# A change to a kernel

A Trainium2 kernel in Tile for eight cores. Each change is traced through the code before it is run; then its result is given, and at the end why.

## The inputs

From the reference program:

~~~python
D_MODEL = 1024
BATCH = 1
SEQ = 512
DEPTH = 1
D_RNN = D_MODEL
RNN_BLOCKS = 16
RNN_BLOCK_W = D_RNN // RNN_BLOCKS
CONV_W = 4
LRU_C = 8.0
HEAD_DIM = 64
N_Q_HEADS = D_MODEL // HEAD_DIM
N_KV_HEADS = 4
GQA_GROUP = N_Q_HEADS // N_KV_HEADS
WINDOW = 128
ATTN_BLOCK = WINDOW
ROPE_THETA = 10000.0
Q_W = N_Q_HEADS * HEAD_DIM
KV_W = N_KV_HEADS * HEAD_DIM
D_FF = 4 * D_MODEL
PLE_DIM = 256
NORM_EPS = 1e-6
IN_WIDTHS = [D_RNN, D_RNN, Q_W, KV_W, KV_W, D_MODEL, D_MODEL]
IN_TOTAL = int(sum(IN_WIDTHS))
SPLIT_IDX = [int(v) for v in np.cumsum(IN_WIDTHS)[:-1]]
kernel_name = 'hybrid_rglru_swa_sink_gated_block'
_drawn_inputs = setup_float32
def setup_float32(seed: int = 0) -> dict:
    key = jax.random.key(0)
    ks = jax.random.split(key, 24)
    f32 = jnp.float32
    L = DEPTH
    def nrm(k, shape, scale):
        return jax.random.normal(k, shape, f32) * scale
    u = jax.random.uniform(ks[10], (L, D_RNN), f32, minval=0.9, maxval=0.999)
    s_a = u ** (1.0 / LRU_C)
    lru_lambda = jnp.log(s_a) - jnp.log1p(-s_a)
    return {
        'x': nrm(ks[0], (BATCH, SEQ, D_MODEL), 1.0),
        'p': nrm(ks[1], (DEPTH, BATCH, SEQ, PLE_DIM), 1.0),
        'g_mix': 1.0 + nrm(ks[2], (L, D_MODEL), 0.02),
        'w_in': nrm(ks[3], (L, D_MODEL, IN_TOTAL), D_MODEL ** -0.5),
        'conv_w': nrm(ks[4], (L, CONV_W, D_RNN), CONV_W ** -0.5),
        'conv_b': nrm(ks[5], (L, D_RNN), 0.01),
        'w_rg': nrm(ks[6], (L, RNN_BLOCKS, RNN_BLOCK_W, RNN_BLOCK_W), RNN_BLOCK_W ** -0.5),
        'b_rg': nrm(ks[7], (L, D_RNN), 0.01),
        'w_ig': nrm(ks[8], (L, RNN_BLOCKS, RNN_BLOCK_W, RNN_BLOCK_W), RNN_BLOCK_W ** -0.5),
        'b_ig': nrm(ks[9], (L, D_RNN), 0.01),
        'lru_lambda': lru_lambda,
        'w_rnn_proj': nrm(ks[11], (L, D_RNN, D_MODEL), D_RNN ** -0.5),
        'q_gain': 1.0 + nrm(ks[12], (L, HEAD_DIM), 0.02),
        'k_gain': 1.0 + nrm(ks[13], (L, HEAD_DIM), 0.02),
        'sinks': nrm(ks[14], (L, N_Q_HEADS), 0.5),
        'w_attn_proj': nrm(ks[15], (L, Q_W, D_MODEL), Q_W ** -0.5),
        'w_out': nrm(ks[16], (L, D_MODEL, D_MODEL), D_MODEL ** -0.5),
        'g_mlp': 1.0 + nrm(ks[17], (L, D_MODEL), 0.02),
        'w_up': nrm(ks[18], (L, D_MODEL, D_FF), D_MODEL ** -0.5),
        'w_down': nrm(ks[19], (L, D_FF, D_MODEL), D_FF ** -0.5),
        'g_ple': 1.0 + nrm(ks[20], (L, D_MODEL), 0.02),
        'w_ple_gate': nrm(ks[21], (L, D_MODEL, D_MODEL), D_MODEL ** -0.5),
        'w_ple_proj': nrm(ks[22], (L, PLE_DIM, D_MODEL), PLE_DIM ** -0.5),
    }
def setup_float32(seed=0):
    import zlib
    import numpy as np
    out = dict(_drawn_inputs(seed))
    spreads = {}
    factors = {'g_mix': 7.687,
     'conv_b': 9.256,
     'b_rg': 57.987,
     'b_ig': 51.896,
     'q_gain': 8.0,
     'k_gain': 8.0,
     'sinks': 64.0,
     'g_mlp': 17.072,
     'g_ple': 200.0,
     'w_ple_gate': 29.144,
     'p': 8.0,
     'w_ple_proj': 8.0}
    for name, (base, spread) in spreads.items():
        noise = np.random.default_rng([zlib.crc32(name.encode()), seed]).standard_normal(out[name].shape)
        drawn = base * np.exp(spread * noise) if base else spread * noise
        out[name] = __import__('jax').numpy.asarray(drawn.astype(out[name].dtype))
    for name, factor in factors.items():
        out[name] = (out[name] * factor).astype(out[name].dtype)
    return out
def setup_inputs():
    return {k: jnp.asarray(v).astype(jnp.bfloat16) for k, v in setup_float32(0).items()}
~~~

## The kernel

This version passes the check below.

~~~python
import numpy as np
import concourse.bass as bass
import concourse.tile as tile
from concourse import mybir
from concourse.masks import make_identity
AF = mybir.ActivationFunctionType
ALU = mybir.AluOpType
AX = mybir.AxisListType
BF = mybir.dt.bfloat16
F32 = mybir.dt.float32
ALL = ("core_a", "core_b", "hbm")
GROUPS = [list(range(8))]
EPS = 1e-6
NEG = -1e30
def input_shard_spec():
    return {
        "x": (None, ALL, None),
        "conv_w": (None, None, ALL),
        "conv_b": (None, ALL),
        "w_rg": (None, ALL, None, None),
        "b_rg": (None, ALL),
        "w_ig": (None, ALL, None, None),
        "b_ig": (None, ALL),
        "lru_lambda": (None, ALL),
        "w_rnn_proj": (None, None, ALL),
        "sinks": (None, ALL),
        "w_attn_proj": (None, None, ALL),
        "w_out": (None, None, ALL),
        "g_mlp": (None, ALL),
        "w_up": (None, None, ALL),
        "w_down": (None, ALL, None),
        "g_ple": (None, ALL),
        "w_ple_gate": (None, None, ALL),
        "w_ple_proj": (None, None, ALL),
    }
def _tables():
    inv = 10000.0 ** (-np.arange(0, 64, 2, dtype=np.float32) / np.float32(64))
    ang = np.arange(512, dtype=np.float32)[:, None] * inv[None, :].astype(np.float32)
    c, s = np.cos(ang).astype(np.float32), np.sin(ang).astype(np.float32)
    both = np.stack([c.reshape(4, 128, 32), s.reshape(4, 128, 32)], 0)
    return np.ascontiguousarray(both.transpose(2, 0, 1, 3).reshape(128, 256))
def kernel(tc, ins, outs):
    nc = tc.nc
    out = outs[0]
    V, S, G, T = nc.vector, nc.scalar, nc.gpsimd, nc.tensor
    ET = mybir.EngineType
    table = nc.inline_tensor(_tables())
    with (
        tc.tile_pool(name="w", bufs=1) as wp,
        tc.tile_pool(name="ex", bufs=1) as xp,
        tc.tile_pool(name="sb", bufs=1) as sp,
        tc.tile_pool(name="tmp", bufs=2) as tp,
        tc.tile_pool(name="ps", bufs=1, space=bass.MemoryType.PSUM) as pp,
    ):
        ring = [1]
        def bank(name, b, shape=(128, 512), dt=F32):
            return pp.tile(list(shape), dt, name=name, tag=f"b{b}", bufs=1)
        def mm(name, shape=(128, 512), dt=F32):
            ring[0] += 1
            return bank(name, ring[0] % 6, shape, dt)
        def tps(name, shape=(128, 1024)):
            return pp.tile(list(shape), BF, name=name, tag="tp", bufs=2)
        def sb(name, shape, dt=F32):
            return sp.tile(list(shape), dt, name=name)
        xh = [xp.tile([128, 4, 8, 64], BF, name=f"xh{c}") for c in range(2)]
        xo = xp.tile([64, 8, 128], BF, name="xo")
        CH = ((0, 128), (128, 256), (256, 512))
        u_all, m_all, h_all = ([xp.tile([128, 8, hi - lo], BF, name=f"{n}_all{c}") for c, (lo, hi) in enumerate(CH)]
                               for n in "umh")
        o_all = [xp.tile([128, 8, 256], BF, name=f"o_all{c}") for c in range(2)]
        s1_all = [xp.tile([128, 8, 2], F32, name=f"s1_all{c}") for c in range(2)]
        d_all = [xp.tile([128, 8, 128], BF, name=f"d_all{t}") for t in range(4)]
        x2_all = [xp.tile([128, 8, 128], BF, name=f"x2_all{t}") for t in range(4)]
        s2_all = [xp.tile([128, 8, 1], F32, name=f"s2_all{t}") for t in range(4)]
        y_all = [xp.tile([128, 8, 128], BF, name=f"y_all{t}") for t in range(4)]
        shared = xh + [xo] + u_all + o_all + m_all + h_all + s1_all + d_all + x2_all + s2_all + y_all
        xs = sb("xs", (128, 512), BF)
        gmb = sb("gmb", (128, 512), BF)
        nc.sync.dma_start(out=xs[:], in_=ins["x"][0].rearrange("t (h c) -> h t c", h=2))
        nc.sync.dma_start(out=gmb[:], in_=ins["g_mix"][0].rearrange("(h c) -> h c", h=2).unsqueeze(1).broadcast_to([2, 64, 512]))
        pid = nc.scalar.partition_id()
        w_in = ins["w_in"][0]
        def cols(dst, start, n, eng):
            eng.dma_start(out=dst, in_=w_in[:, bass.ds(start, n)].rearrange("(k p) f -> p k f", p=128))
        wx, wg, wga, wgb = (wp.tile([128, 8, 128], BF, name=n) for n in ("wx", "wg", "wga", "wgb"))
        wqkv = wp.tile([128, 8, 256], BF, name="wqkv")
        cols(wx[:], pid * 128, 128, nc.scalar)
        cols(wqkv[:, :, 0:128], pid * 128 + 2048, 128, nc.scalar)
        wkv = w_in[:, 3072:3584].rearrange("(k p) (a f) -> p k a f", p=128, a=2)
        gain = sb("gain", (128, 2, 64), BF)
        nc.sync.dma_start(out=gain[:, 0, :], in_=ins["q_gain"][0:1, :].broadcast_to([128, 64]))
        nc.sync.dma_start(out=gain[:, 1, :], in_=ins["k_gain"][0:1, :].broadcast_to([128, 64]))
        tab = sb("tab", (128, 2, 4, 32))
        nc.sync.dma_start(out=tab[:].rearrange("p a t d -> p (a t d)"), in_=table[:, :])
        vec = sb("vec", (8, 128), BF)
        vec2 = sb("vec2", (2, 128), BF)
        wgs = sb("wgs", (128, 2, 64), BF)
        sink_b = sb("sink_b", (128, 2), BF)
        xt = sb("xt", (64, 8, 128), BF)
        idb = sb("idb", (128, 128), BF)
        onec = sb("onec", (128, 1))
        pm = sb("pm", (128, 2, 64))
        mhalf = sb("mhalf", (128, 6))
        zero = sb("zero", (128, 128), BF)
        v_sb = sb("v_sb", (128, 4, 65), BF)
        V.memset(zero[:], 0.0)
        epsc = sb("epsc", (128, 1))
        V.memset(epsc[:], EPS)
        V.memset(mhalf[:], -0.5)
        V.memset(onec[:], 1.0)
        oneb = sb("oneb", (128, 1), BF)
        V.memset(oneb[:], 1.0)
        one8 = sb("one8", (128, 8))
        V.memset(one8[:], 1.0)
        V.memset(v_sb[:, :, 64:65], 1.0)
        with tc.collective(
            replica_groups=GROUPS, sems=len(shared), shared_outs=[a[:] for a in shared]
        ) as cc, tc.manual_schedule(engines={ET.PE, ET.Activation, ET.DVE, ET.Pool, ET.SP}):
            sem = dict(zip([a.name for a in shared], cc.sems))
            def exchange(dst, src, **pattern):
                inc = cc.remote_dma_broadcast_einops(dst[:], src, remote_sem=sem[dst.name], **pattern)
                cc.wait_inc(sem[dst.name], inc, acquire=[dst[:]])
            def gather(dst, src):
                exchange(dst, src, repeat="R p f -> S p R f")
            def a2a(dst, src):
                exchange(dst, src, rearrange="R p S f -> S p R f")
            make_identity(nc, idb[:])
            for i, n in enumerate(("conv_b", "b_rg", "b_ig", "lru_lambda")):
                G.dma_start(out=vec[i:i + 1, :], in_=ins[n][0:1, :])
            G.dma_start(out=vec[4:8, :], in_=ins["conv_w"][0])
            G.dma_start(out=wgs[:, 0, :], in_=ins["w_rg"][0].rearrange("b i j -> (b i) j"))
            G.dma_start(out=wgs[:, 1, :], in_=ins["w_ig"][0].rearrange("b i j -> (b i) j"))
            G.dma_start(out=sink_b[:], in_=ins["sinks"][0:1, :].broadcast_to([128, 2]))
            dum = sb("dum", (128, 1))
            S.activation(dum[:], onec[:], AF.Sqrt)
            wps = bank("warm", 5)
            def spin(n):
                w = wps
                for i in range(n):
                    T.matmul(w[:, 0:128], zero[:], zero[:], start=True, stop=True)
            ssx = sb("ssx", (128, 1))
            jx = tp.tile([128, 512], BF, name="jx", bufs=1)
            V.tensor_tensor_reduce(out=jx[:], in0=xs[:], in1=xs[:], scale=1.0, scalar=0.0,
                                   op0=ALU.mult, op1=ALU.add, accum_out=ssx[:])
            for h in range(2):
                hs = slice(64 * h, 64 * h + 64)
                V.tensor_copy(pm[hs, :, :], idb[hs, hs].unsqueeze(1).broadcast_to([64, 2, 64]))
            sxp = bank("sxp", 0, (128, 1))
            spin(12)
            T.matmul(sxp[:], pm[:].rearrange("p a b -> p (a b)"), ssx[:], start=True, stop=True)
            rx = sb("rx", (128, 1))
            S.activation(rx[:], sxp[:], AF.Sqrt, scale=1.0 / 1024, bias=epsc[:])
            V.reciprocal(rx[:], rx[:])
            spin(9)
            hx = sb("hx", (128, 512), BF)
            hxT = [sb(f"hxT{c}", (128, 4, 64), BF) for c in range(2)]
            for c in range(2):
                cs = slice(256 * c, 256 * c + 256)
                V.scalar_tensor_tensor(out=hx[:, cs], in0=xs[:, cs], scalar=rx[:], in1=gmb[:, cs],
                                       op0=ALU.mult, op1=ALU.mult)
            for c in range(2):
                hps = tps(f"hps{c}", (128, 256))
                for j in range(2):
                    T.transpose(hps[:, 128 * j:128 * j + 128], hx[:, 256 * c + 128 * j:256 * c + 128 * j + 128], idb[:])
                V.tensor_copy(hxT[c][:].rearrange("p a b -> p (a b)"), hps[:])
                exchange(xh[c], hxT[c][:], repeat="R p c t -> S p c R t")
            G.memset(wqkv[0:1, 0, 128:129], 0.0)
            pid2 = nc.sync.partition_id()
            for a in range(2):
                nc.sync.dma_start(out=wqkv[:, :, 128 + 64 * a:192 + 64 * a],
                                  in_=wkv[:, :, a, bass.ds((pid2 // 2) * 64, 64)])
            cols(wg[:], pid2 * 128 + 1024, 128, nc.sync)
            cols(wga[:], pid2 * 128 + 3584, 128, nc.sync)
            cols(wgb[:], pid2 * 128 + 4608, 128, nc.sync)
            nc.sync.dma_start(out=xt[:].rearrange("p s f -> p (s f)"), in_=ins["x"][0])
            for i, n in enumerate(("g_mlp", "g_ple")):
                nc.sync.dma_start(out=vec2[i:i + 1, :], in_=ins[n][0:1, :])
            p_sb = sb("p_sb", (128, 4, 256), BF)
            nc.sync.dma_start(out=p_sb[:], in_=ins["p"][0, 0].rearrange("(t p) f -> p t f", p=128))
            def load_w(name, key, n, k=8):
                w = wp.tile([128, k, n], BF, name=name)
                nc.sync.dma_start(out=w[:], in_=ins[key][0].rearrange("(k p) f -> p k f", p=128))
                return w
            wpp = load_w("wpp", "w_ple_proj", 128, 2)
            wrp = load_w("wrp", "w_rnn_proj", 128)
            wap = load_w("wap", "w_attn_proj", 128)
            wo = load_w("wo", "w_out", 128)
            wu = load_w("wu", "w_up", 512)
            wd = wp.tile([128, 4, 1024], BF, name="wd")
            wd_in = ins["w_down"][0].rearrange("(k p) f -> p k f", p=128)
            nc.sync.dma_start(out=wd[:, 0:1, :], in_=wd_in[:, 0:1, :])
            wpg = wp.tile([128, 8, 128], BF, name="wpg")
            spin(10)
            hT = {}
            for c in range(2):
                for j in range(2):
                    for h in range(2):
                        hT[4 * h + 2 * c + j] = xh[c][:, 2 * j + h].rearrange("p r t -> p (r t)")
            KO = [0, 4, 1, 5, 2, 6, 3, 7]
            vps = tps("vps", (128, 8))
            T.transpose(vps[:], vec[:], idb[0:8, 0:8])
            spin(10)
            cv = sb("cv", (128, 10))
            sp_ = sb("sp_", (128, 1))
            hb = sb("hb", (128, 2))
            c8 = sb("c8", (128, 1))
            gq = sb("gq", (128, 2, 64))
            V.tensor_scalar(out=gq[:, 0, :], in0=gain[:, 0, :], scalar1=0.125, scalar2=None, op0=ALU.mult)
            V.tensor_copy(gq[:, 1, :], gain[:, 1, :])
            gn = sb("gn", (128, 2, 32))
            V.tensor_scalar(out=gn[:], in0=gq[:, :, 32:64], scalar1=-1.0, scalar2=None, op0=ALU.mult)
            rc = sb("rc", (128, 4, 3, 64))
            rs = sb("rs", (128, 4, 3, 64))
            for h, g in ((0, 0), (1, 0), (2, 1)):
                bc = [128, 4, 32]
                V.tensor_mul(rc[:, :, h, 0:32], tab[:, 0], gq[:, g:g + 1, 0:32].broadcast_to(bc))
                V.tensor_mul(rc[:, :, h, 32:64], tab[:, 0], gq[:, g:g + 1, 32:64].broadcast_to(bc))
                V.tensor_mul(rs[:, :, h, 0:32], tab[:, 1], gn[:, g:g + 1, :].broadcast_to(bc))
                V.tensor_mul(rs[:, :, h, 32:64], tab[:, 1], gq[:, g:g + 1, 0:32].broadcast_to(bc))
                if h == 0:
                    V.tensor_copy(cv[:, 0:8], vps[:])
                    V.tensor_scalar(out=hb[:], in0=cv[:, 1:3], scalar1=0.5, scalar2=None, op0=ALU.mult)
                    S.activation(sp_[:], cv[:, 3:4], AF.Softplus, scale=-1.0)
                    S.activation(dum[:], sp_[:], AF.Tanh)
            V.tensor_scalar(out=c8[:], in0=sp_[:], scalar1=-8.0, scalar2=None, op0=ALU.mult)
            sink = sb("sink", (128, 2, 2))
            nsink = sb("nsink", (128, 2, 2))
            V.tensor_copy(sink[:], sink_b[:].unsqueeze(1).broadcast_to([128, 2, 2]))
            V.tensor_scalar(out=nsink[:], in0=sink[:], scalar1=-1.0, scalar2=None, op0=ALU.mult)
            wrg, wig = sb("wrg", (128, 128), BF), sb("wig", (128, 128), BF)
            for w, i in ((wrg, 0), (wig, 1)):
                G.memset(w[:], 0.0)
                for b in range(2):
                    G.tensor_copy(w[64 * b:64 * b + 64, 64 * b:64 * b + 64], wgs[64 * b:64 * b + 64, i, :])
            mask = sb("mask", (128, 2, 128))
            G.memset(mask[:], 0.0)
            G.affine_select(out=mask[:, 0, :], in_=mask[:, 0, :], compare_op=ALU.is_ge, fill=NEG, base=-1,
                            pattern=[[1, 128]], channel_multiplier=-1)
            G.affine_select(out=mask[:, 1, :], in_=mask[:, 1, :], compare_op=ALU.is_ge, fill=NEG, base=0,
                            pattern=[[-1, 128]], channel_multiplier=1)
            def z_part(ps, w, ks):
                for k in ks:
                    T.matmul(ps[:], w[:, k, :], hT[k], start=(k == KO[0]), stop=(k == KO[-1]))
            qps_ = [bank(f"qkv{i}", 1 + i, (128, 2, 256)) for i in range(2)]
            def qkv_mm(p, i, ks):
                t = 2 * p + i
                for k in ks:
                    T.matmul(qps_[p][:, i, :], hT[k][:, t * 128:(t + 1) * 128], wqkv[:, k, :],
                             start=(i == 0 and k == KO[0]), stop=(i == 1 and k == KO[-1]))
            zx = bank("zx", 0)
            z_part(zx, wx, KO[:4])
            z_part(zx, wx, KO[4:])
            for i in range(2):
                qkv_mm(0, i, KO)
            qkv_mm(1, 0, KO[:4])
            xc = sb("xc", (128, 512))
            S.activation(xc[:], zx[:], AF.Identity, scale=cv[:, 7:8], bias=cv[:, 0:1])
            xcb = sb("xcb", (128, 512), BF)
            for d in range(1, 4):
                dst = xc if d < 3 else xcb
                V.scalar_tensor_tensor(out=dst[:, d:512], in0=zx[:, 0:512 - d], scalar=cv[:, 7 - d:8 - d],
                                       in1=xc[:, d:512], op0=ALU.mult, op1=ALU.add)
                if d == 2:
                    G.tensor_copy(xcb[:, 0:3], xc[:, 0:3])
            qT = sb("qT", (128, 4, 128), BF)
            kT = sb("kT", (128, 4, 128), BF)
            rq_, ro_ = {}, {}
            def qk_square(p):
                ps = qps_[p]
                sq = tp.tile([128, 6, 64], F32, name="sq")
                S.activation(sq[:].rearrange("p (a b) d -> p a (b d)", a=2), ps[:, :, 0:192], AF.Square)
                return sq
            def v_copy(p):
                S.activation(v_sb[:, 2 * p:2 * p + 2, 0:64], qps_[p][:, :, 192:256], AF.Copy)
            def qk_sum(p, sq):
                ss = tp.tile([128, 6], F32, name="ss")
                V.tensor_reduce(out=ss[:], in_=sq[:], axis=AX.X, op=ALU.add)
                rq = tp.tile([128, 2, 3], F32, name="rq")
                rq_[p] = rq
                ss_[p] = ss
                if p == 0:
                    k_rstd(0)
            ss_ = {}
            def k_rstd(p):
                rq, ss = rq_[p], ss_[p]
                rf = rq[:].rearrange("p a b -> p (a b)")
                G.tensor_scalar(out=rf, in0=ss[:], scalar1=1.0 / 64, scalar2=EPS, op0=ALU.mult, op1=ALU.add)
                G.tensor_tensor(out=rq[:, :, 2], in0=rq[:, :, 2], in1=mhalf[:, 0:2], op=ALU.pow)
            def q_rstd(p):
                rq = rq_[p]
                G.tensor_tensor(out=rq[:, :, 0:2], in0=rq[:, :, 0:2],
                                in1=mhalf[:, 0:4].rearrange("p (a b) -> p a b", a=2), op=ALU.pow)
            def rope_t1(p):
                t1 = tp.tile([128, 2, 3, 64], F32, name="t1")
                t2 = tp.tile([128, 2, 3, 64], F32, name="t2")
                qr = tp.tile([128, 2, 3, 64], BF, name="qr")
                ro_[p] = (t1, t2, qr)
                V.tensor_mul(t1[:], qps_[p][:, :, 0:192].rearrange("p t (h d) -> p t h d", h=3),
                             rc[:, 2 * p:2 * p + 2])
            def rope_t2(p, halves=(0, 1)):
                t1, t2, qr = ro_[p]
                ps = qps_[p][:, :, 0:192].rearrange("p t (h d) -> p t h d", h=3)
                ts_ = slice(2 * p, 2 * p + 2)
                for a in halves:
                    lo, hi = 32 * a, 32 - 32 * a
                    V.tensor_mul(t2[:, :, :, lo:lo + 32], ps[:, :, :, hi:hi + 32], rs[:, ts_, :, lo:lo + 32])
            def q_add(p):
                t1, t2, qr = ro_[p]
                V.tensor_add(qr[:, :, 0:2, :], t1[:, :, 0:2, :], t2[:, :, 0:2, :])
            def k_scale(p):
                t1, t2, qr = ro_[p]
                G.tensor_add(t1[:, :, 2, :], t1[:, :, 2, :], t2[:, :, 2, :])
                G.tensor_mul(qr[:, :, 2, :], t1[:, :, 2, :], rq_[p][:, :, 2:3].broadcast_to([128, 2, 64]))
            def q_T(p):
                t1, t2, qr = ro_[p]
                qps = tps(f"qps{p}", (128, 2, 128))
                for i in range(2):
                    T.transpose(qps[:, i, :], qr[:, i, 0:2, :].rearrange("p h d -> p (h d)"), idb[:])
                kq_[p] = [(qT, qps)]
            def k_T(p):
                t1, t2, qr = ro_[p]
                kps = tps(f"kps{p}", (128, 2, 128))
                for i in range(2):
                    for h in range(2):
                        T.transpose(kps[64 * h:64 * h + 64, i, :], qr[:, i, 2, :], idb[:])
                kq_[p].append((kT, kps))
            kq_ = {}
            def kq_copy(p, which=(0, 1)):
                for w in which:
                    dst, src = kq_[p][w]
                    V.tensor_copy(dst[:, 2 * p:2 * p + 2, :], src[:])
            s_, pb_, es_ = {}, {}, {}
            def scores(c):
                ss_ = []
                for h in range(2):
                    hs = slice(64 * h, 64 * h + 64)
                    sps = bank(f"sps{c}{h}", h, (128, 2, 256))
                    for i in range(2):
                        n = 2 * c + i
                        if n == 0:
                            T.matmul(sps[:, 0, 128:256], qT[hs, 0, :], kT[hs, 0, :], start=True, stop=True)
                        else:
                            T.matmul(sps[:, i, :], qT[hs, n, :], kT[hs, n - 1:n + 1, :].rearrange("p a b -> p (a b)"),
                                     start=True, stop=True)
                    ss_.append(sps)
                s_[c] = ss_
            mx_ = {}
            def max_i(c, i):
                if i == 0:
                    mx_[c] = (tp.tile([128, 2, 2], F32, name="mx"), tp.tile([128, 2, 2, 256], F32, name="sv"))
                mx, sv = mx_[c]
                for h in range(2):
                    lo = 128 if 2 * c + i == 0 else 0
                    V.tensor_tensor_reduce(out=sv[:, i, h, lo:256], in0=s_[c][h][:, i, lo:256],
                                           in1=mask[:].rearrange("p a b -> p (a b)")[:, lo:256],
                                           scale=1.0, scalar=NEG, op0=ALU.add, op1=ALU.max,
                                           accum_out=mx[:, i, h:h + 1])
            def max_fin(c, fill=(None, None)):
                mx, sv = mx_[c]
                nm = tp.tile([128, 2, 2], F32, name="nm")
                V.scalar_tensor_tensor(out=nm[:], in0=mx[:], scalar=-1.0, in1=rq_[c][:, :, 0:2],
                                       op0=ALU.mult, op1=ALU.mult)
                if fill[0]:
                    fill[0]()
                V.tensor_tensor(out=nm[:], in0=nm[:], in1=nsink[:], op=ALU.min)
                if fill[1]:
                    fill[1]()
                ea = tp.tile([128, 2, 2], F32, name="ea")
                V.tensor_add(ea[:], nm[:], sink[:])
                s_[c] = (sv, nm, ea)
            def exps(c):
                sv, nm, ea = s_[c]
                pb = tp.tile([128, 2, 2, 256], BF, name="pb")
                for i in range(2):
                    for h in range(2):
                        lo = 128 if 2 * c + i == 0 else 0
                        S.activation(pb[:, i, h, lo:256], sv[:, i, h, lo:256], AF.Exp, bias=nm[:, i, h:h + 1],
                                     scale=rq_[c][:, i, h:h + 1])
                S.activation(ea[:], ea[:], AF.Exp)
                pb_[c] = pb
            o_sb = [sb(f"o_sb{c}", (128, 256), BF) for c in range(2)]
            pT_s = {}
            def p_T(c, parts=(0, 1)):
                pb = pb_[c]
                if 0 in parts:
                    pT_s[c] = tp.tile([128, 2, 2, 2, 128], BF, name="pT")
                pT = pT_s[c]
                for i in parts:
                    lo = 1 if 2 * c + i == 0 else 0
                    pps = tps(f"pps{c}{i}", (128, 2, 2, 128))
                    for h in range(2):
                        for a in range(lo, 2):
                            T.transpose(pps[:, h, a, :], pb[:, i, h, a * 128:(a + 1) * 128], idb[:])
                    if c == 0:
                        V.tensor_copy(pT[:, i, :, lo:2, :], pps[:, :, lo:2, :])
                    else:
                        S.activation(pT[:, i, :, lo:2, :], pps[:, :, lo:2, :], AF.Copy)
            ops_ = {}
            def pv_mm(c):
                pT = pT_s[c]
                ops = bank(f"ops{c}", 2 - 2 * c, (128, 2, 2, 65))
                for i in range(2):
                    n = 2 * c + i
                    for h in range(2):
                        for a in range(1 if n == 0 else 0, 2):
                            T.matmul(ops[:, i, h, :], pT[:, i, h, a, :], v_sb[:, n - 1 + a, :],
                                     start=(a == 1 if n == 0 else a == 0), stop=(a == 1))
                ops_[c] = ops
            def pv_out(c):
                ops = ops_[c]
                ea = s_[c][2]
                den = tp.tile([128, 2, 2], F32, name="den")
                V.tensor_add(den[:], ops[:, :, :, 64], ea[:])
                V.reciprocal(den[:], den[:])
                ot = tp.tile([128, 2, 2, 64], BF, name="ot")
                V.tensor_mul(ot[:], ops[:, :, :, 0:64], den[:].unsqueeze(3).broadcast_to([128, 2, 2, 64]))
                ot_[c] = ot
            ot_ = {}
            otp_ = {}
            def o_T_mm(c):
                ot = ot_[c]
                otp = tps(f"otp{c}", (128, 2, 128))
                for i in range(2):
                    T.transpose(otp[:, i, :], ot[:, i].rearrange("p h d -> p (h d)"), idb[:])
                otp_[c] = otp
            def o_T(c):
                V.tensor_copy(o_sb[c][:], otp_[c][:].rearrange("p a b -> p (a b)"))
            sq0 = qk_square(0)
            v_copy(0)
            gr, gi = bank("gr", 3), bank("gi", 4)
            T.matmul(gr[:], wrg[:], xcb[:], start=True, stop=True)
            T.matmul(gi[:], wig[:], xcb[:], start=True, stop=True)
            qkv_mm(1, 0, KO[4:])
            qkv_mm(1, 1, KO)
            qk_sum(0, sq0)
            thr, thi = sb("thr", (128, 512)), sb("thi", (128, 512))
            S.activation(thr[:], gr[:], AF.Tanh, bias=hb[:, 0:1], scale=0.5)
            S.activation(thi[:], gi[:], AF.Tanh, bias=hb[:, 1:2], scale=0.5)
            a2 = sb("a2", (128, 512))
            S.activation(a2[:], thr[:], AF.Exp, bias=c8[:], scale=c8[:])
            sq1_ = qk_square(1)
            hm = thr
            av = a2
            bt = thi
            zg = bank("zg", 5)
            rope_t1(0)
            rope_t2(0)
            q_add(0)
            k_scale(0)
            q_T(0)
            kq_copy(0, (0,))
            V.tensor_scalar(out=hm[:], in0=a2[:], scalar1=1.0, scalar2=-1e-30, op0=ALU.subtract, op1=ALU.min)
            k_T(0)
            kq_copy(0, (1,))
            q_rstd(0)
            qk_sum(1, sq1_)
            k_rstd(1)
            z_part(zg, wg, KO[:2])
            scores(0)
            z_part(zg, wg, KO[2:])
            S.activation(av[:], a2[:], AF.Sqrt)
            S.activation(hm[:], hm[:], AF.Sqrt, scale=-0.25)
            rope_t1(1)
            max_i(0, 0)
            max_i(0, 1)
            max_fin(0, (lambda: rope_t2(1, (0,)), lambda: rope_t2(1, (1,))))
            q_add(1)
            k_scale(1)
            q_rstd(1)
            V.scalar_tensor_tensor(out=bt[:], in0=thi[:], scalar=1.0, in1=xcb[:], op0=ALU.add, op1=ALU.mult)
            G.tensor_mul(bt[:], bt[:], hm[:])
            exps(0)
            v_copy(1)
            zga, zgb = bank("zga", 3), bank("zgb", 4)
            z_part(zga, wga, KO[:4])
            q_T(1)
            k_T(1)
            kq_copy(1)
            scores(1)
            p_T(0, (0,))
            max_i(1, 0)
            z_part(zga, wga, KO[4:6])
            p_T(0, (1,))
            max_i(1, 1)
            z_part(zga, wga, KO[6:])
            pv_mm(0)
            pv_out(0)
            max_fin(1)
            gl = sb("gl", (128, 512))
            S.activation(gl[:], zg[:], AF.Square, scale=float(np.sqrt(0.044715)))
            z_part(zgb, wgb, KO[:2])
            o_T_mm(0)
            o_T(0)
            gather(o_all[0], o_sb[0][:])
            z_part(zgb, wgb, KO[2:])
            exps(1)
            def gelu_tanh(c):
                cs = slice(256 * c, 256 * c + 256)
                V.scalar_tensor_tensor(out=gl[:, cs], in0=gl[:, cs], scalar=1.0, in1=zg[:, cs], op0=ALU.add, op1=ALU.mult)
                S.activation(gl[:, cs], gl[:, cs], AF.Tanh, scale=float(np.sqrt(2 / np.pi)))
            hr = xc
            u_sb = sb("u_sb", (128, 512), BF)
            def lru_out(c):
                cs = slice(256 * c, 256 * c + 256)
                V.tensor_tensor_scan(hr[:, cs], av[:, cs], bt[:, cs], 0.0 if c == 0 else hr[:, 255:256],
                                     op0=ALU.mult, op1=ALU.add)
            def gelu_out(c):
                cs = slice(256 * c, 256 * c + 256)
                V.scalar_tensor_tensor(out=gl[:, cs], in0=gl[:, cs], scalar=1.0, in1=zg[:, cs], op0=ALU.add, op1=ALU.mult)
                V.scalar_tensor_tensor(out=u_sb[:, cs], in0=gl[:, cs], scalar=0.5, in1=hr[:, cs], op0=ALU.mult, op1=ALU.mult)
                for k, (lo, hi) in enumerate(CH):
                    if lo // 256 == c:
                        gather(u_all[k], u_sb[:, lo:hi])
            gelu_tanh(0)
            gelu_tanh(1)
            lru_out(0)
            gelu_out(0)
            lru_out(1)
            gelu_out(1)
            a2a(xo, xt[:])
            p_T(1)
            sdum = bank("sdum", 1)
            def spin2(n):
                for i in range(n):
                    T.matmul(sdum[:, 0:128], zero[:], zero[:], start=True, stop=True)
            pv_mm(1)
            pv_out(1)
            spin2(8)
            id2 = sb("id2", (64, 64), BF)
            V.tensor_scalar(out=id2[:], in0=idb[0:64, 0:64], scalar1=2.0, scalar2=None, op0=ALU.mult)
            gh = sb("gh", (128, 1))
            vps2 = tps("vps2", (128, 2))
            T.transpose(vps2[:], vec2[:], idb[0:2, 0:2])
            V.tensor_copy(cv[:, 8:10], vps2[:])
            V.tensor_scalar(out=gh[:], in0=cv[:, 8:9], scalar1=0.5, scalar2=None, op0=ALU.mult)
            sga, sgb = sb("sga", (128, 512)), sb("sgb", (128, 512))
            S.activation(sga[:], zga[:], AF.Tanh, scale=0.5)
            S.activation(sgb[:], zgb[:], AF.Tanh, scale=0.5)
            eh = sb("eh", (128, 4, 128))
            def embed():
                pT_ = sb("pT_", (128, 2, 512), BF)
                ps = mm("ptp", (128, 2, 512), BF)
                for k in range(2):
                    for t in range(4):
                        T.transpose(ps[:, k, t * 128:(t + 1) * 128], p_sb[:, t, k * 128:(k + 1) * 128], idb[:])
                S.activation(pT_[:], ps[:], AF.Copy)
                emb_.append(pT_)
            emb_ = []
            def embed_b():
                pT_ = emb_[0]
                eps_ = mm("eps")
                for t in range(4):
                    for k in range(2):
                        T.matmul(eps_[:, t * 128:(t + 1) * 128], pT_[:, k, t * 128:(t + 1) * 128], wpp[:, k, :],
                                 start=(k == 0), stop=(k == 1))
                S.activation(eh[:].rearrange("p t c -> p (t c)"), eps_[:], AF.Copy, scale=0.5)
            x1ps_ = {}
            m1_, m2_ = {}, {}
            def yb_mm(c):
                yb = mm(f"yb{c}", (128, 256))
                for r in range(8):
                    T.matmul(yb[:], wap[:, r, :], o_all[c][:, r, :], start=(r == 0), stop=(r == 7))
                m2 = tp.tile([128, 256], F32, name="m2")
                V.scalar_tensor_tensor(out=m2[:], in0=sgb[:, 256 * c:256 * c + 256], scalar=1.0, in1=yb[:],
                                       op0=ALU.add, op1=ALU.mult)
                m2_[c] = m2
            def ya_mm(c):
                lo, hi = CH[c]
                ya = mm(f"ya{c}", (128, hi - lo))
                for r in range(8):
                    T.matmul(ya[:], wrp[:, r, :], u_all[c][:, r, :], start=(r == 0), stop=(r == 7))
                m1 = sb(f"m1{c}", (128, hi - lo))
                V.scalar_tensor_tensor(out=m1[:], in0=sga[:, lo:hi], scalar=1.0, in1=ya[:],
                                       op0=ALU.add, op1=ALU.mult)
                m1_[c] = m1
            def merge(c):
                lo, hi = CH[c]
                mg = sb(f"mg{c}", (128, hi - lo), BF)
                V.tensor_add(mg[:], m1_[c][:], m2_[lo // 256][:, lo % 256:lo % 256 + hi - lo])
                gather(m_all[c], mg[:])
            def x1_id(c):
                lo, hi = CH[c]
                ps = mm(f"x1ps{c}", (128, hi - lo))
                for i in range((hi - lo) // 64):
                    T.matmul(ps[:, i * 64:(i + 1) * 64], xo[:, lo // 64 + i, :], id2[:], start=(i == 0), stop=False)
                x1ps_[c] = ps
            x1b = sb("x1b", (128, 512), BF)
            sq1 = sb("sq1", (128, 512), BF)
            def out_proj(c):
                lo, hi = CH[c]
                ps = x1ps_[c]
                for r in range(8):
                    T.matmul(ps[:], wo[:, r, :], m_all[c][:, r, :], start=False, stop=(r == 7))
                hg = sb(f"hg{c}", (128, hi - lo), BF)
                S.activation(hg[:], ps[:], AF.Copy, scale=gh[:])
                gather(h_all[c], hg[:])
            def x1_keep(c):
                lo, hi = CH[c]
                S.activation(sq1[:, lo:hi], x1ps_[c][:], AF.Square, scale=0.5)
                V.tensor_scalar(out=x1b[:, lo:hi], in0=x1ps_[c][:], scalar1=0.5, scalar2=None, op0=ALU.mult)
            def stats1(c):
                stp = mm(f"stp{c}", (128, 2))
                for i in range(2):
                    T.matmul(stp[:, i:i + 1], sq1[:, (2 * c + i) * 128:(2 * c + i + 1) * 128], oneb[:], start=True, stop=True)
                st = tp.tile([128, 2], F32, name="st")
                V.tensor_copy(st[:], stp[:])
                gather(s1_all[c], st[:])
            ff_ = [tp.tile([128, 4, 256], BF, name="ff") for c in range(2)]
            def up(c, ms):
                lo, hi = CH[c]
                ff = ff_[lo // 256]
                for m in ms:
                    ups = mm(f"ups{c}{m}", (128, hi - lo))
                    for r in range(8):
                        T.matmul(ups[:], wu[:, r, m * 128:(m + 1) * 128], h_all[c][:, r, :],
                                 start=(r == 0), stop=(r == 7))
                    rl = tp.tile([128, 256], F32, name="rl")
                    S.activation(rl[:, 0:hi - lo], ups[:], AF.Relu)
                    V.scalar_tensor_tensor(out=ff[:, m, lo % 256:lo % 256 + hi - lo], in0=ups[:], scalar=0.0,
                                           in1=rl[:, 0:hi - lo], op0=ALU.max, op1=ALU.mult)
            def rstd1(c):
                r1 = tp.tile([128, 2], F32, name="r1")
                V.tensor_reduce(out=r1[:], in_=s1_all[c][:].rearrange("p r t -> p t r"), axis=AX.X, op=ALU.add)
                V.tensor_scalar(out=r1[:], in0=r1[:], scalar1=1.0 / 1024, scalar2=EPS, op0=ALU.mult, op1=ALU.add)
                V.reciprocal(r1[:], r1[:])
                return r1
            def down(t, r1):
                i = t % 2
                ff = ff_[t // 2]
                dsb = tp.tile([128, 8, 128], BF, name="dsb")
                df = dsb[:].rearrange("p s f -> p (s f)")
                for lo, hi in ((0, 512), (512, 1024)) if t < 3 else ((0, 512), (512, 768), (768, 1024)):
                    dps = mm(f"dps{t}{lo}", (128, hi - lo))
                    for m in range(4):
                        T.matmul(dps[:], ff[:, m, i * 128:(i + 1) * 128], wd[:, m, lo:hi],
                                 start=(m == 0), stop=(m == 3))
                    if lo == 0 or hi == 768:
                        S.activation(df[:, lo:hi], dps[:], AF.Copy, scale=r1[:, i:i + 1])
                    else:
                        V.tensor_scalar(out=df[:, lo:hi], in0=dps[:], scalar1=r1[:, i:i + 1], scalar2=None,
                                        op0=ALU.mult)
                a2a(d_all[t], dsb[:])
            x2k_, xx_, gps_, r2_ = {}, {}, {}, {}
            dp_ = {}
            def pair(t, eng):
                dp = tp.tile([128, 4, 128], BF, name="dp")
                eng.tensor_tensor(out=dp[:], in0=d_all[t][:, 0:4, :], in1=d_all[t][:, 4:8, :], op=ALU.add)
                dp_[t] = dp
            def sum_mm(t):
                ts_ = slice(t * 128, (t + 1) * 128)
                d, n = (dp_[t], 4) if t in dp_ else (d_all[t], 8)
                xx = mm(f"xx{t}", (128, 128))
                T.matmul(xx[:], idb[:], x1b[:, ts_], start=True, stop=False)
                for r in range(n):
                    T.matmul(xx[:], d[:, r, :], idb[:], start=False, stop=(r == n - 1))
                xy = mm(f"xy{t}", (128, 128))
                T.matmul(xy[:], x1b[:, ts_], idb[:], start=True, stop=False)
                for r in range(n):
                    T.matmul(xy[:], idb[:], d[:, r, :], start=False, stop=(r == n - 1))
                xx_[t] = (xx, xy)
            def sum_out(t):
                xx, xy = xx_[t]
                x2g = tp.tile([128, 128], BF, name="x2g")
                V.tensor_scalar(out=x2g[:], in0=xx[:], scalar1=cv[:, 9:10], scalar2=None, op0=ALU.mult)
                gather(x2_all[t], x2g[:])
                jk = tp.tile([128, 128], F32, name="jk")
                st2 = tp.tile([128, 1], F32, name="st2")
                S.activation(jk[:], xy[:], AF.Square, accum_out=st2[:])
                gather(s2_all[t], st2[:])
            def keep(t):
                x2k = tp.tile([128, 128], F32, name="x2k", bufs=4)
                V.tensor_copy(x2k[:], xx_[t][1][:])
                x2k_[t] = x2k
            def gate_mm(t):
                gps = mm(f"gps{t}", (128, 128))
                for r in range(8):
                    T.matmul(gps[:], x2_all[t][:, r, :], wpg[:, r, :], start=(r == 0), stop=(r == 7))
                gps_[t] = gps
            def rstd2(t):
                r2 = tp.tile([128, 1], F32, name="r2", bufs=4)
                j2 = tp.tile([128, 8], F32, name="j2")
                V.tensor_tensor_reduce(out=j2[:], in0=s2_all[t][:].rearrange("p r t -> p (r t)"), in1=one8[:],
                                       scale=4.0 / 1024, scalar=4.0 * EPS, op0=ALU.mult, op1=ALU.add,
                                       accum_out=r2[:])
                G.tensor_tensor(out=r2[:], in0=r2[:], in1=mhalf[:, 0:1], op=ALU.pow)
                r2_[t] = r2
            th_ = {}
            def gate_th(t):
                th = tp.tile([128, 128], F32, name="th")
                S.activation(th[:], gps_[t][:], AF.Tanh, scale=r2_[t][:])
                th_[t] = th
            def gate_out(t):
                th = th_[t]
                V.scalar_tensor_tensor(out=th[:], in0=th[:], scalar=1.0, in1=eh[:, t, :], op0=ALU.add, op1=ALU.mult)
                yo = tp.tile([128, 128], BF, name="yo")
                V.tensor_add(yo[:], th[:], x2k_[t][:])
                gather(y_all[t], yo[:])
            def store(t):
                nc.sync.dma_start(out=out[0, t * 128:(t + 1) * 128, :],
                                  in_=y_all[t][:].rearrange("p r f -> p (r f)"))
            yb_mm(0)
            ya_mm(0)
            merge(0)
            o_T_mm(1)
            ya_mm(1)
            merge(1)
            o_T(1)
            gather(o_all[1], o_sb[1][:])
            x1_id(0)
            x1_id(1)
            embed()
            ya_mm(2)
            out_proj(0)
            out_proj(1)
            embed_b()
            yb_mm(1)
            merge(2)
            x1_keep(0)
            x1_keep(1)
            up(0, range(4))
            stats1(0)
            G.memset(wd[0:1, 1, 0:1], 0.0)
            nc.sync.dma_start(out=wd[:, 1:4, :], in_=wd_in[:, 1:4, :])
            G.memset(wpg[0:1, 0, 0:1], 0.0)
            nc.sync.dma_start(out=wpg[:], in_=ins["w_ple_gate"][0].rearrange("(k p) f -> p k f", p=128))
            up(1, range(4))
            x1_id(2)
            out_proj(2)
            r10 = rstd1(0)
            down(0, r10)
            x1_keep(2)
            down(1, r10)
            stats1(1)
            pair(0, G)
            up(2, range(4))
            pair(1, G)
            r11 = rstd1(1)
            sum_mm(0)
            sum_out(0)
            keep(0)
            down(2, r11)
            sum_mm(1)
            sum_out(1)
            keep(1)
            rstd2(0)
            down(3, r11)
            pair(2, V)
            gate_mm(0)
            gate_th(0)
            rstd2(1)
            gate_mm(1)
            gate_th(1)
            sum_mm(2)
            sum_out(2)
            gate_out(0)
            keep(2)
            sum_mm(3)
            sum_out(3)
            gate_out(1)
            rstd2(2)
            gate_mm(2)
            gate_th(2)
            store(0)
            keep(3)
            gate_out(2)
            store(1)
            rstd2(3)
            gate_mm(3)
            gate_th(3)
            gate_out(3)
            store(2)
            store(3)
~~~

## The check

Each version is built for the chip and then run in the instruction-level simulator with its race detector on. The run must end, and the outputs must be finite and agree with the reference within bounds. A version can fail by a data race, a semaphore race, a deadlock, NaN or inf, wrong values, a read of memory that it has not written, or a refusal by the build. The simulator fills memory that was never written with NaN and refuses most reads of bytes that still belong to an earlier tile. Tile gives a tile its slot at its first write; tiles of one tag take their slots in the order in which the code first writes them, while other ready work may be reordered; a deadlock over slots is found when the kernel is built.

## Change 1, to the kernel above

~~~diff
--- before.py
+++ after.py
@@ -391,10 +391,7 @@
                     for h in range(2):
                         for a in range(lo, 2):
                             T.transpose(pps[:, h, a, :], pb[:, i, h, a * 128:(a + 1) * 128], idb[:])
-                    if c == 0:
-                        V.tensor_copy(pT[:, i, :, lo:2, :], pps[:, :, lo:2, :])
-                    else:
-                        S.activation(pT[:, i, :, lo:2, :], pps[:, :, lo:2, :], AF.Copy)
+                    V.tensor_copy(pT[:, i, :, lo:2, :], pps[:, :, lo:2, :])
             ops_ = {}
             def pv_mm(c):
                 pT = pT_s[c]
@@ -471,29 +468,21 @@
             G.tensor_mul(bt[:], bt[:], hm[:])
             exps(0)
             v_copy(1)
+            gl = sb("gl", (128, 512))
+            S.activation(gl[:], zg[:], AF.Square, scale=float(np.sqrt(0.044715)))
             zga, zgb = bank("zga", 3), bank("zgb", 4)
             z_part(zga, wga, KO[:4])
             q_T(1)
+            kq_copy(1, (0,))
+            p_T(0, (0,))
             k_T(1)
-            kq_copy(1)
-            scores(1)
-            p_T(0, (0,))
-            max_i(1, 0)
+            kq_copy(1, (1,))
             z_part(zga, wga, KO[4:6])
             p_T(0, (1,))
-            max_i(1, 1)
             z_part(zga, wga, KO[6:])
+            scores(1)
             pv_mm(0)
-            pv_out(0)
-            max_fin(1)
-            gl = sb("gl", (128, 512))
-            S.activation(gl[:], zg[:], AF.Square, scale=float(np.sqrt(0.044715)))
-            z_part(zgb, wgb, KO[:2])
-            o_T_mm(0)
-            o_T(0)
-            gather(o_all[0], o_sb[0][:])
-            z_part(zgb, wgb, KO[2:])
-            exps(1)
+            z_part(zgb, wgb, KO[:4])
             def gelu_tanh(c):
                 cs = slice(256 * c, 256 * c + 256)
                 V.scalar_tensor_tensor(out=gl[:, cs], in0=gl[:, cs], scalar=1.0, in1=zg[:, cs], op0=ALU.add, op1=ALU.mult)
@@ -513,18 +502,27 @@
                         gather(u_all[k], u_sb[:, lo:hi])
             gelu_tanh(0)
             gelu_tanh(1)
+            pv_out(0)
+            o_T_mm(0)
+            z_part(zgb, wgb, KO[4:])
+            sga, sgb = sb("sga", (128, 512)), sb("sgb", (128, 512))
+            S.activation(sga[:], zga[:], AF.Tanh, scale=0.5)
             lru_out(0)
+            o_T(0)
+            gather(o_all[0], o_sb[0][:])
             gelu_out(0)
             lru_out(1)
             gelu_out(1)
+            S.activation(sgb[:], zgb[:], AF.Tanh, scale=0.5)
             a2a(xo, xt[:])
-            p_T(1)
+            max_i(1, 0)
+            max_i(1, 1)
+            max_fin(1)
+            exps(1)
             sdum = bank("sdum", 1)
             def spin2(n):
                 for i in range(n):
                     T.matmul(sdum[:, 0:128], zero[:], zero[:], start=True, stop=True)
-            pv_mm(1)
-            pv_out(1)
             spin2(8)
             id2 = sb("id2", (64, 64), BF)
             V.tensor_scalar(out=id2[:], in0=idb[0:64, 0:64], scalar1=2.0, scalar2=None, op0=ALU.mult)
@@ -533,9 +531,6 @@
             T.transpose(vps2[:], vec2[:], idb[0:2, 0:2])
             V.tensor_copy(cv[:, 8:10], vps2[:])
             V.tensor_scalar(out=gh[:], in0=cv[:, 8:9], scalar1=0.5, scalar2=None, op0=ALU.mult)
-            sga, sgb = sb("sga", (128, 512)), sb("sgb", (128, 512))
-            S.activation(sga[:], zga[:], AF.Tanh, scale=0.5)
-            S.activation(sgb[:], zgb[:], AF.Tanh, scale=0.5)
             eh = sb("eh", (128, 4, 128))
             def embed():
                 pT_ = sb("pT_", (128, 2, 512), BF)
@@ -701,23 +696,27 @@
             yb_mm(0)
             ya_mm(0)
             merge(0)
-            o_T_mm(1)
             ya_mm(1)
             merge(1)
+            x1_id(0)
+            x1_id(1)
+            p_T(1, (0,))
+            p_T(1, (1,))
+            out_proj(0)
+            out_proj(1)
+            pv_mm(1)
+            pv_out(1)
+            embed()
+            ya_mm(2)
+            o_T_mm(1)
             o_T(1)
             gather(o_all[1], o_sb[1][:])
-            x1_id(0)
-            x1_id(1)
-            embed()
-            ya_mm(2)
-            out_proj(0)
-            out_proj(1)
+            x1_keep(0)
+            x1_keep(1)
+            up(0, range(4))
             embed_b()
             yb_mm(1)
             merge(2)
-            x1_keep(0)
-            x1_keep(1)
-            up(0, range(4))
             stats1(0)
             G.memset(wd[0:1, 1, 0:1], 0.0)
             nc.sync.dma_start(out=wd[:, 1:4, :], in_=wd_in[:, 1:4, :])
~~~

### Trace

1. Hunks in order.
 - `p_T`: the `c == 1` copy of `pps` to `pT` moves from ACT to DVE; tag "tp" in PSUM, tile `pT` in SBUF.
 - Middle section: `gl` and its Square move up; `kq_copy(1)` is split around `p_T(0, (0,))` and `k_T(1)`; `scores(1)` comes after `zga`; `max_i(1,*)`, `max_fin(1)`, `exps(1)` leave this place; `zgb` is split at `KO[:4]`. Banks 0, 1, 2, 3, 4, 5 and tag "tp".
 - After `gelu_tanh`: `pv_out(0)`, `o_T_mm(0)`, the rest of `zgb`, and `sga`/`sgb` come in; `gather(o_all[0], ...)` now precedes the `u_all` gathers.
 - After `a2a(xo, xt[:])`: `max_i(1,*)`, `max_fin(1)`, `exps(1)` come in; `p_T(1)`, `pv_mm(1)`, `pv_out(1)` go out.
 - Before `eh`: the `sga`/`sgb` lines are removed (moved up).
 - Tail: `x1_id(0)`, `x1_id(1)`, `p_T(1,...)`, `out_proj(0)`, `out_proj(1)`, `pv_mm(1)`, `pv_out(1)`, `embed`, `ya_mm(2)`, `o_T_mm(1)`, `o_T(1)`, the gather of `o_all[1]`, `x1_keep(0)`, `x1_keep(1)`, `up(0)`, `embed_b`, `yb_mm(1)`, `merge(2)`. Banks come from the `mm` ring, plus bank 0 for `ops1`.

2. `p_T`. `V.tensor_copy(pT[:, i, :, lo:2, :], pps[:, :, lo:2, :])` is one bf16 tensor input from PSUM and an SBUF output. VectorE reads PSUM in any dtype at element alignment, so the operand is legal. For `c = 1`, `lo` is 0 for both `i`, so all of `pT` is written before `pv_mm(1)` reads it.

3. Tag "tp", `bufs=2`. New order of first writes: hps0, hps1, vps, qps0, kps0, qps1, pps00, kps1, pps01, otp0, vps2, pps10, pps11, otp1. Can `kps1` wait for something later? It takes the slot of `qps1`, whose reader `kq_copy(1, (0,))` stands before `k_T(1)`. `pps01` takes that of `pps00`, copied inside `p_T(0, (0,))`. `otp0` takes that of `kps1`, read by `kq_copy(1, (1,))`, earlier. `vps2` needs `pps01` copied, and it is, in `p_T(0, (1,))`. `pps10` follows `o_T(0)`, `pps11` follows `V.tensor_copy(cv[:, 8:10], vps2[:])`, and `otp1` follows the copy of `pps10`. No cycle in this tag.

4. `kq_copy(1, (0,))` before `k_T(1)`: `q_T` sets `kq_[p] = [(qT, qps)]`, so index 0 exists; `k_T` appends index 1 before `kq_copy(1, (1,))`. `scores(1)` reads `qT` and `kT` columns 1 to 3, all written by then. It holds at trace time and for data.

5. `gl`: its new place follows `exps(0)`, and `zg` was finished by `z_part(zg, wg, KO[2:])` before. `gelu_tanh` still comes later. The name `sga` is made before its Tanh and after the last `z_part(zga, ...)`; `sgb` is read after `z_part(zgb, wgb, KO[4:])`. Both are written before `yb_mm(0)` and `ya_mm(0)` read them.

6. Banks in the middle section. `sps10` (b0) and `sps11` (b1) first need `max_i(0, 0)` and `max_i(0, 1)`, which stand earlier. `sdum` (b1) needs `max_i(1, *)`, which now stands just before it on DVE. Does DVE need anything from PE after `sdum` to get there? DVE runs `gelu_out`, then `max_i(1, *)`; those need `zg`, `sps1*` and `hr`, all produced earlier. Closed. `ops0` (b2) follows the last reader of `qkv1`: `rope_t2(1, ...)`, `v_copy(1)` and `rope_t1(1)` all stand before it.

7. `pT`, `pb`, `sv`, `mx`, `nm`, `ea` have two slots in pool "tmp" and two users each, so no reuse arises. `ot` and `den` likewise.

8. The tail changes which tile of bank 0 comes when. The ring starts at `ring = [1]` and `mm` adds one before taking `ring[0] % 6`. Calls in the new order:
 - `yb0`: 2, b2; its earlier tile `ops0` was read by `pv_out(0)`.
 - `ya0`: 3, b3; `zga` was read by the `sga` Tanh.
 - `ya1`: 4, b4; `zgb` was read by the `sgb` Tanh.
 - `x1ps0`: 5, b5; `zg` was read by `gelu_out(1)`.
 - `x1ps1`: 6, b0; its earlier tile `sps10` was read by `max_i(1, *)`.
 Then `pv_mm(1)` runs `bank(f"ops{c}", 2 - 2 * c, ...)` with `c = 1`, that is bank 0 again, tag "b0", `bufs=1`.

9. Question: is `x1ps1` free when `ops1` is first written? Its accessors are the `x1_id(1)` matmuls, the `out_proj(1)` matmuls, `S.activation(hg[:], ps[:], AF.Copy, scale=gh[:])`, and `x1_keep(1)`: `S.activation(sq1[:, lo:hi], x1ps_[c][:], AF.Square, scale=0.5)` on ACT and `V.tensor_scalar(out=x1b[:, lo:hi], in0=x1ps_[c][:], ...)` on DVE. `x1_keep(1)` stands after `pv_mm(1)`, `pv_out(1)`, `embed`, `ya_mm(2)`, `o_T_mm(1)` and `o_T(1)`. In the earlier kernel `ops1` was written and read before `x1ps1` existed, so this order is new.

10. Follow the wait on DVE. The first write of `ops1` on PE waits for the release of `x1ps1`, which needs the DVE `x1b` instruction of `x1_keep(1)`. DVE's order puts `pv_out(1)` first: `V.tensor_add(den[:], ops[:, :, :, 64], ea[:])` reads `ops1`, so it waits for `pv_mm(1)`. Hence PE waits for DVE's later instruction, and DVE stands at an earlier one that waits for PE. That is a cycle.

11. Does another order open it? The block is under `tc.manual_schedule(engines={ET.PE, ET.Activation, ET.DVE, ET.Pool, ET.SP})`, so the listed order is taken to be each engine's order. The ACT side closes a second cycle: `S.activation(pT_[:], ps[:], AF.Copy)` in `embed` stands before the Square of `x1_keep(1)` and needs the `ptp` transposes, which are behind `pv_mm(1)` on PE. Each tile of the tag is first written in code order, so `ops1` cannot go ahead of `x1ps1` either: `x1_id(1)` writes first.

12. Could `ops1` simply overwrite `x1ps1`? With `bufs=1` under one tag there is one slot, and its release depends on all accessors of the earlier tile. So the outcome is a wait without end, not wrong values.

13. Remaining places, briefly. `x1ps0` in b5 is next taken by ring value 11. New calls after `x1ps1`: `ptp` 7 (b1), `ya2` 8 (b2), four `ups0*` 9 to 12 (b3, b4, b5, b0). `ups02` in b5 comes after `x1_keep(0)`, so that one is fine. Each gather keeps its own `sem[dst.name]`, so its moved position changes no count.

14. Weighing: operands, the "tp" tag, new names and the other banks close. The bank 0 sequence `x1ps1`, `ops1` closes a cycle between PE and DVE, and again between PE and ACT, on every run that keeps the written order. The forecast is a deadlock over the b0 slot, found when the kernel is built. The remaining doubt is only whether the builder would move `x1_keep(1)` ahead in spite of the manual schedule.

Verdict before the run: it deadlocks (chance of passing: 4 in 100).

### Result

The version deadlocked.

~~~text
concourse.bass_interp.DeadlockException: Deadlock detected!
Tile ops1_702 (needed by I-703, InstMatmult from kernel.py::403) is waiting for a slot of tag 'b0' of pool 'ps' (bufs=1); all of that tag's slots are held by x1ps1_662.
If the tiles on a line above must be live at the same time, raise bufs= for their tag or give some of them another tag.
Core 0, ins I-704, InstMatmult from kernel.py::403 deadlocked waiting for instruction I-703, InstMatmult from kernel.py::403 to start in instruction I-704
Core 0, ins I-705, InstMatmult from kernel.py::403 deadlocked waiting for instruction I-704, InstMatmult from kernel.py::403 to start in instruction I-705
Core 0, ins I-709, InstMatmult from kernel.py::403 deadlocked waiting for instruction I-704, InstMatmult from kernels/tile_own_a
~~~

## Trying a fix

Step 10 found it: ops1_702, needed by I-703, waits for the sole b0 slot, held by x1ps1_662; the other printed waits follow from that, and the last is cut. A repair needs a bank whose readers stand earlier; b3 qualifies, since ya0 is already read.

~~~diff
--- before.py
+++ after.py
@@ -396,5 +396,5 @@
             def pv_mm(c):
                 pT = pT_s[c]
-                ops = bank(f"ops{c}", 2 - 2 * c, (128, 2, 2, 65))
+                ops = bank(f"ops{c}", 2 + c, (128, 2, 2, 65))
                 for i in range(2):
                     n = 2 * c + i
~~~

`ops0` stays in b2 and `ops1` takes b3, after `ya0`, whose reader in `ya_mm(0)` stands earlier. The next b3 tile, `ups00`, follows `pv_out(1)` on DVE. `ups03` now follows `x1ps1` in b0, after `x1_keep(1)`. The ring count and the PSUM total stay the same. The risk is a fault elsewhere in the moved order that the deadlock hid; the bank and tp sequences show none. Chance of passing: 89 in 100.

The patched version passed the check.

The pass confirms that moving `ops1` from b0 to b3 removes the deadlock and that the moved order hides no second fault which the check finds; the patched version was not run on a chip. The patch cures the fault and keeps every hunk of change 1. It ties `ops1` to `ya0` before it and `ups00` after it. Bank 4, between `ya1` and `ups01`, would likely serve as well. Nor is another bank the only repair: `x1_keep(1)` placed after `out_proj(1)` and before `pv_mm(1)` would likely free b0 in time. No hunk was tested alone.

## Why change 1 failed

One slot per bank tag, freed only after every accessor of its tile, and engine order kept by `tc.manual_schedule` decide the case; the first rule is in the message and the code's `bufs=1`, the second in the code. Before the change bank 0 was safe because `pv_mm(1)` and `pv_out(1)` preceded `x1_id(1)`, so `ops1` was read before the ring came round to that bank.

On a chip. The build stops while the instructions are being ordered, so no program exists and nothing reaches a chip.

The trace in hindsight. The forecast was right. Steps 8 to 10 decided it. Two side remarks are inexact, and nothing rests on them: in step 4 `scores(1)` reads columns 1 to 3 of `kT` but only 2 and 3 of `qT`, and in step 1 the gather of `o_all[0]` stood ahead of the `u_all` gathers before the change too. The second cycle of step 11, through `embed` on ACT, hangs on the same `b0` slot; the patched version has neither. Step 11 took the written order as each engine's order; the doubt left in step 14 is settled, since the build did not move `x1_keep(1)` ahead.

To carry over. When a block that uses a fixed PSUM bank with one slot moves past tiles drawn from a ring over the same banks, recount the ring and check that no accessor of the tile then holding that bank waits for the block, through its data or through the order of any engine.
